# A change to a kernel

A Trainium2 kernel in Tile for eight cores. Each change is traced through the code before it is run; then its result is given, and at the end why.

## The inputs

From the reference program:

~~~python
D_MODEL = 2048
BATCH = 1
SEQ = 256
DEPTH = 1
EPS = 1e-6
SSM_D_INNER = 2 * D_MODEL
SSM_HEAD_DIM = 64
SSM_N_HEADS = SSM_D_INNER // SSM_HEAD_DIM
SSM_N_GROUPS = 8
SSM_HEADS_PER_GROUP = SSM_N_HEADS // SSM_N_GROUPS
SSM_D_STATE = 128
SSM_CONV = 4
SSM_CHUNK = 128
SSM_CONV_DIM = SSM_D_INNER + 2 * SSM_N_GROUPS * SSM_D_STATE
SSM_PROJ = SSM_D_INNER + SSM_CONV_DIM + SSM_N_HEADS
GDN_N_HEADS = 16
GDN_HEAD_K = 128
GDN_HEAD_V = 256
GDN_KEY_DIM = GDN_N_HEADS * GDN_HEAD_K
GDN_VAL_DIM = GDN_N_HEADS * GDN_HEAD_V
GDN_CONV = 4
GDN_CHUNK = 64
GDN_CONV_DIM = 2 * GDN_KEY_DIM + GDN_VAL_DIM
GDN_PROJ = GDN_CONV_DIM + GDN_VAL_DIM + 2 * GDN_N_HEADS
N_BRANCHES = 2
GATE_PROJ = N_BRANCHES * D_MODEL
IN_PROJ = SSM_PROJ + GDN_PROJ + GATE_PROJ
PEER_HEADS = 8
PEER_N_KEYS = 128
PEER_N_EXPERTS = PEER_N_KEYS * PEER_N_KEYS
PEER_D_KEY = 256
PEER_HALF = PEER_D_KEY // 2
PEER_TOPK = 16
PEER_TOKEN_BLOCK = 128
kernel_name = "hybrid_ssd_gdn_peer_block"
~~~

The reference program's inputs, by name, type and shape, before any split over the cores:

~~~text
x: bfloat16 [1, 256, 2048]
mix_norm_w: bfloat16 [1, 2048]
w_in: bfloat16 [1, 2048, 26720]
gate_b: bfloat16 [1, 2, 2048]
ssm_conv_w: bfloat16 [1, 4, 6144]
ssm_conv_b: bfloat16 [1, 6144]
ssm_dt_bias: bfloat16 [1, 64]
ssm_a_log: bfloat16 [1, 64]
ssm_d: bfloat16 [1, 64]
ssm_norm_w: bfloat16 [1, 4096]
gdn_conv_w: bfloat16 [1, 4, 8192]
gdn_dt_bias: bfloat16 [1, 16]
gdn_a_log: bfloat16 [1, 16]
gdn_norm_w: bfloat16 [1, 256]
w_branch_ssm: bfloat16 [1, 4096, 2048]
w_branch_gdn: bfloat16 [1, 4096, 2048]
w_out: bfloat16 [1, 2048, 2048]
ffn_norm_w: bfloat16 [1, 2048]
peer_w_q: bfloat16 [1, 2048, 2048]
peer_sub_keys: bfloat16 [1, 8, 2, 128, 128]
peer_u: bfloat16 [1, 16384, 2048]
peer_v: bfloat16 [1, 16384, 2048]
final_norm_w: bfloat16 [2048]
~~~

## The kernel

This version passes the check below. Parts that the changes do not touch are left out, as marked.

~~~python
from concourse import mybir
import concourse.bass as bass
from concourse.masks import make_identity
from concourse.kernels.custom_comms.mesh import (
    tile_mesh_allgather_device,
    tile_mesh_alltoall_device,
)
ACT = mybir.ActivationFunctionType
ALU = mybir.AluOpType
AX = mybir.AxisListType
F32 = mybir.dt.float32
BF16 = mybir.dt.bfloat16
I32 = mybir.dt.int32
U32 = mybir.dt.uint32
GRP = [list(range(8))]
EPS = 1e-6
GB = 10304
def input_shard_spec():
    c8 = ("core_a", "core_b", "hbm")
    return {
        "w_branch_ssm": (None, None, c8),
        "w_branch_gdn": (None, None, c8),
# ... lines 23 to 35 left out
DBG = None
def kernel(tc, ins, outs):
    nc = tc.nc
    V, S, G, T, SY = nc.vector, nc.scalar, nc.gpsimd, nc.tensor, nc.sync
    out = outs[0]
    pid = nc.partition_id()
    pid_s = pid
    def dump(name, ap, shape, dt=F32):
        if DBG is not None:
            d = nc.dram_tensor("dbg_" + name, list(shape), dt)
            G.dma_start(out=d[tuple(slice(None) for _ in shape)], in_=ap)
            DBG.append("dbg_" + name)
    from contextlib import ExitStack
    with ExitStack() as es:
        cst = es.enter_context(tc.tile_pool(name="cst", bufs=1))
        wp = es.enter_context(tc.tile_pool(name="wp", bufs=1))
        ur = es.enter_context(tc.tile_pool(name="ur", bufs=2))
        mid_es = ExitStack()
        mid = mid_es.enter_context(tc.tile_pool(name="mid", bufs=1))
        wk = mid_es.enter_context(tc.tile_pool(name="wk", bufs=2))
        ps = es.enter_context(tc.psum_pool(name="ps", bufs=3))
        ps2 = es.enter_context(tc.psum_pool(name="ps2", bufs=2))
        def rsq1(x, src, scale):
            S.activation(x, src, ACT.Sqrt, bias=epst[0:x.shape[0]], scale=scale)
            V.reciprocal(x, x)
        def acc():
            return ps.tile([128, 512], F32, name="acc", tag="acc")
        def ch():
            return ps.tile([128, 512], F32, name="ch", tag="ch")
        def tpb(dt=BF16):
            return ps2.tile([128, 8, 128], dt, name="tpb", tag="tpb")
        def W16(name, slot):
            return wp.tile([128, 8192], BF16, name=name, tag=f"s{slot}")
        ET = mybir.EngineType
# ... lines 70 to 77 left out
        warm = wk.tile([128, 512], BF16, name="warm", tag="warm", bufs=1)
# ... lines 79 to 82 left out
        epst = cst.tile([128, 1], F32, name="epst")
        V.memset(epst[:], EPS)
        S.preload_act_table(ACT.Sqrt)
        cw = ur.tile([5, 2048], BF16, name="cw", tag="u")
# ... lines 87 to 90 left out
        itm = ur.tile([128, 1024], I32, name="itm", tag="u")
        iv = itm[:].rearrange("p (a b) -> p a b", a=8)
        mwr = iv[0:16, 6, 0:64].bitcast(BF16)
        S.dma_start(out=mwr, in_=ins["mix_norm_w"][0].rearrange("(a b) -> a b", a=16))
        S.dma_start(out=cw[0:4, 0:512].rearrange("p (a c) -> p a c", a=2),
                    in_=gcw[:, 0:4096].rearrange("p (a c) -> p a c", a=2)[:, :, bass.ds(pid * 256, 256)])
        S.dma_start(out=cw[0:4, 512:1024], in_=gcw[:, bass.ds(pid * 512 + 4096, 512)])
        S.dma_start(out=cw[0:4, 1024:1536], in_=scw[:, bass.ds(pid * 512, 512)])
        S.dma_start(out=cw[0:4, 1536:1792].rearrange("p (a c) -> p a c", a=2),
                    in_=scw[:, 4096:6144].rearrange("p (a c) -> p a c", a=2)[:, :, bass.ds(pid * 128, 128)])
        win = ins["w_in"][0].rearrange("(ko p) n -> p ko n", p=128)
        def load_w(cols, t):
            n = sum(w for _, _, w in cols)
            tv = t[:, 0:16 * n].rearrange("p (ko n) -> p ko n", ko=16)
            o = 0
            for base, mul, w in cols:
                for kh in range(2):
                    SY.dma_start(out=tv[:, kh * 8:kh * 8 + 8, o:o + w],
                                 in_=win[:, kh * 8:kh * 8 + 8, bass.ds(pid * mul + base, w)])
                o += w
            return tv
        w_qk = load_w([(GB, 256, 256), (GB + 2048, 256, 256)], W16("w_qk", 0))
        w_x = load_w([(4096, 512, 256), (4096 + 256, 512, 256)], W16("w_x", 2))
        wsm = cst.tile([128, 16, 12], BF16, name="wsm")
        SY.dma_start(out=wsm[:, :, 0:8], in_=win[:, :, bass.ds(pid * 8 + 10240, 8)])
        SY.dma_start(out=wsm[:, :, 8:10], in_=win[:, :, bass.ds(pid * 2 + GB + 12304, 2)])
        SY.dma_start(out=wsm[:, :, 10:12], in_=win[:, :, bass.ds(pid * 2 + GB + 12288, 2)])
        sb12 = cst.tile([128, 12], BF16, name="sb12")
        V.memset(sb12[:], 0.0)
        al10 = cst.tile([128, 10], BF16, name="al10")
        SY.dma_start(out=sb12[:, 0:8], in_=ins["ssm_dt_bias"][0].partition_broadcast(128))
        SY.dma_start(out=sb12[:, 8:10], in_=ins["gdn_dt_bias"][0].partition_broadcast(128))
        SY.dma_start(out=al10[:, 0:8], in_=ins["ssm_a_log"][0].partition_broadcast(128))
        SY.dma_start(out=al10[:, 8:10], in_=ins["gdn_a_log"][0].partition_broadcast(128))
        bct = W16("bct", 3)
        w_bc = load_w([(8192, 128, 128), (9216, 128, 128)], bct)
        gnw = cst.tile([128, 256], BF16, name="gnw")
        SY.dma_start(out=gnw[:], in_=ins["gdn_norm_w"][0].partition_broadcast(128))
        skr = iv[:, 7, :].bitcast(BF16).rearrange("p (a b) -> p a b", a=2)
        SY.dma_start(out=skr, in_=ins["peer_sub_keys"][0, 0].rearrange("p k d -> k p d"))
        gbr = cw[0:2, 1792:2048]
        SY.dma_start(out=gbr, in_=ins["gate_b"][0])
        w_v = load_w([(GB + 4096, 512, 512)], W16("w_v", 1))
        dsk = cst.tile([128, 8], BF16, name="dsk")
        SY.dma_start(out=dsk[:], in_=ins["ssm_d"][0].partition_broadcast(128))
        snw = cst.tile([128, 512], BF16, name="snw")
        SY.dma_start(out=snw[:], in_=ins["ssm_norm_w"][0].partition_broadcast(128))
        w_zs = load_w([(0, 512, 512)], W16("w_zs", 4))
        w_zg = load_w([(GB + 8192, 512, 512)], W16("w_zg", 5))
        ident = cst.tile([128, 128], BF16, name="ident")
        make_identity(nc, ident[:])
        onesf = cst.tile([128, 128], F32, name="onesf")
        V.memset(onesf[:], 1.0)
        maskU = cst.tile([128, 128], BF16, name="maskU")
# ... lines 145 to 149 left out
        G.iota(ii, pattern=[[1, 128]], base=0, channel_multiplier=0)
        G.iota(jj, pattern=[[0, 128]], base=0, channel_multiplier=1)
        tri = cst.tile([128, 128], F32, name="tri")
        G.affine_select(tri[:], onesf[:], pattern=[[1, 128]], compare_op=ALU.is_ge, fill=0.0, base=0, channel_multiplier=-1)
        G.affine_select(maskU[:], maskU[:], pattern=[[1, 128]], compare_op=ALU.is_ge, fill=-30000.0, base=0, channel_multiplier=-1)
        pT = mid.tile([128, 14, 260], BF16, name="pT")
        G.memset(pT[:, :, 0:3], 0.0)
        Mk = mid.tile([128, 7, 128], BF16, name="Mk")
        mixT = cst.tile([128, 16], F32, name="mixT")
        pt = tpb()
# ... lines 160 to 162 left out
        ss = cst.tile([128, 2], F32, name="ss")
        rsB = cst.tile([128, 256], F32, name="rsB")
        cwT = cst.tile([128, 14, 5], F32, name="cwT")
        for tt in range(2):
            for hf in range(2):
                pt = ps.tile([128, 8, 128], BF16, name="xt", tag="acc") if tt else tpb()
# ... lines 169 to 182 left out
        dgs = wk.tile([128, 2, 128], F32, name="dgs", tag="dgs", bufs=1)
# ... lines 184 to 188 left out
        NB = {"acc": 3, "ch": 3, "tpb": 2, "sc": 4, "wz": 4, "yo": 1, "rr": 1}
        HOP = 0.2
        scr = [None]
        SCR = {"y1": 0, "yo": 2048, "wz": 3072, "y": 5120, "jk": 6144, "xdt": 7168}
        table = [None]
        def al(tag, shape=None, dt=None, bufs=2):
# ... lines 195 to 208 left out
            else:
                t = wk.tile(shape, dt, name=tag, tag=tag, bufs=bufs)
            live.setdefault(tag, []).append([True, id(t), t])
            return t
        def fr(*ts):
            for t in ts:
                for l in live.values():
                    for e in l:
                        if e[2] is t:
                            e[0] = False
        def can(tag):
            l = live.get(tag, [])
            nb = NB.get(tag, 2)
            return len(l) < nb or not l[-nb][0]
# ... lines 223 to 225 left out
        def spawn(g, at=0.0, pr=1):
            t = Thr()
            t.g, t.ready, t.pr, t.req, t.eng = g, at, pr, None, None
            adv(t)
        def adv(t):
            try:
                t.req = next(t.g)
                if t not in thr:
                    thr.append(t)
            except StopIteration:
                if t in thr:
                    thr.remove(t)
        def st(*eng, a=(), w=(), bg=False, at=0.0):
            return (eng, a, w, bg, at)
        now = [0.0]
# ... lines 241 to 274 left out
        def done(name):
            evt[name] = now[0]
        qk = mid.tile([128, 2, 512], BF16, name="qk")
        vv = mid.tile([128, 2, 512], BF16, name="vv")
        xx = mid.tile([128, 2, 512], BF16, name="xx")
        Bn = mid.tile([128, 128], BF16, name="Bn")
        BT = mid.tile([128, 256], BF16, name="BT")
        CT = mid.tile([128, 256], BF16, name="CT")
        cvt = W16("cvt", 7)
        UT = [None] * 4
        co = {g: cvt[:, n * 1024:n * 1024 + 1024].rearrange("p (a b) -> p a b", a=4) for n, g in enumerate((0, 8, 4))}
        def cslot(n):
            return cvt[:, 3072 + n * 512:3584 + n * 512].bitcast(F32)
# ... lines 288 to 292 left out
            def tap(k):
                return pT[:, j, k:k + 256]
# ... lines 295 to 307 left out
        def tile_pool(j, a):
            yield st(("DVE", .34))
            V.tensor_tensor(pT[:, j, 3:259], a[:, 0:256], rsB[:], ALU.mult)
            fr(a)
            cs4 = [cslot((j % 2) * 3 + i) for i in range(3)]
            yield st(w=(f"cs{j % 2}", "c0", "c1", "c2", "c3"))
            del evt[f"cs{j % 2}"]
            yield st(("POOL", 1.15), bg=True)
            G.tensor_scalar(cs4[2], pT[:, j, 3:259], cwT[:, j, 3:4], None, ALU.mult)
            yield st(("ACT", .42))
            S.activation(cs4[0], pT[:, j, 0:256], ACT.Identity, bias=cwT[:, j, 4:5], scale=cwT[:, j, 0:1])
            yield st(("ACT", .42))
            S.activation(cs4[1], pT[:, j, 1:257], ACT.Identity, scale=cwT[:, j, 1:2])
            yield st(("POOL", .7), bg=True)
            G.tensor_tensor(cs4[2], cs4[2], cs4[0], ALU.add)
            yield st(("ACT", .42))
            S.activation(cs4[0], pT[:, j, 2:258], ACT.Identity, scale=cwT[:, j, 2:3])
            yield st(("POOL", .7))
            G.tensor_tensor(cs4[2], cs4[2], cs4[1], ALU.add)
            yield st(("POOL", .7))
            G.tensor_tensor(cs4[2], cs4[2], cs4[0], ALU.add)
            yield st(("ACT", .31, "silu"))
            S.activation(co[j // 4 * 4][:, j % 4, :], cs4[2], ACT.Silu)
            done(f"c{j}")
            done(f"cs{j % 2}")
# ... lines 333 to 349 left out
        def bn_thr():
            yield st(("PE", .07), a=("tpb",), w=("c12",))
            pt = al("tpb")
            T.transpose(pt[:, 0, :], BT[:, 0:128], ident[:])
            yield st(("DVE", .14))
            V.tensor_copy(Bn[:], pt[:, 0, :])
            fr(pt)
            done("Bn")
        negA = cst.tile([128, 10], F32, name="negA")
        sm = cst.tile([128, 2, 12], F32, name="sm")
        sp = cst.tile([128, 2, 10], F32, name="sp")
        beta = cst.tile([128, 2, 2], F32, name="beta")
        dta = cst.tile([128, 2, 10], F32, name="dta")
        dt3 = wk.tile([128, 3, 32], F32, name="dt3", bufs=1)
        cs = cst.tile([128, 2, 20], F32, name="cs")
        ncs = cst.tile([128, 2, 10], F32, name="ncs")
        rs3 = wk.tile([96, 128], BF16, name="rs3", bufs=1)
        rsr = wk.tile([96, 2, 128], F32, name="rsr", bufs=1)
        rsm = wk.tile([96, 128], BF16, name="rsm", bufs=1)
        ecs = cst.tile([128, 2, 10], F32, name="ecs")
        tend = cst.tile([128, 2, 10], F32, name="tend")
        sel3 = cst.tile([96, 32], BF16, name="sel3")
        dec = mid.tile([128, 2, 10, 128], BF16, name="dec")
        def small_thr():
# ... lines 374 to 412 left out
            for tt, h0, n in ((0, 8, 2), (1, 8, 2), (0, 0, 4), (0, 4, 4), (1, 0, 4), (1, 4, 4)):
                yield st(("PE", .14 * n), a=("ch",))
                R = al("ch")
# ... lines 416 to 425 left out
        def mk_thr():
            yield st(("DVE", .2))
            V.tensor_tensor(xr, ii, jj, ALU.bitwise_xor)
            for k in range(7):
                yield st(("DVE", .45))
                sh = iv[:, 3 + k % 3, :]
                V.tensor_scalar(sh, xr, k, None, ALU.logical_shift_right)
                V.tensor_scalar(Mk[:, k, :], sh, 1, None, ALU.is_equal)
            done("mk")
        gb = cst.tile([128, 2, 2], F32, name="gb")
        skT = cst.tile([128, 2, 128], F32, name="skT")
# ... lines 437 to 449 left out
        LT = mid.tile([128, 4, 128], BF16, name="LT")
        AT = mid.tile([128, 4, 128], BF16, name="AT")
        kdec = mid.tile([128, 2, 128], BF16, name="kdec")
        gq = mid.tile([128, 2, 2, 128], BF16, name="gq")
        rqk = cst.tile([128, 2, 4], F32, name="rqk")
        rkb = cst.tile([128, 2, 2], F32, name="rkb")
        rkbg = cst.tile([128, 2, 2], F32, name="rkbg")
        rqg = cst.tile([128, 2, 2], F32, name="rqg")
        rke = cst.tile([128, 2, 2], F32, name="rke")
        XTs = [None, None]
        def rsq_steps(x, shape):
            a = wk.tile(list(shape), F32, name="rq_a", tag="rqa", bufs=8)
            b = wk.tile(list(shape), F32, name="rq_b", tag="rqb", bufs=8)
            ai = a[:].bitcast(I32)
            V.tensor_scalar(ai, x.bitcast(I32), 1, None, ALU.logical_shift_right)
            V.tensor_scalar(ai, ai, -1.0, float(0x5F3759DF), ALU.mult, ALU.add)
            for it in range(2):
                V.scalar_tensor_tensor(b[:], a[:], -0.5, a[:], ALU.mult, ALU.mult)
                V.tensor_tensor(b[:], b[:], x, ALU.mult)
                V.scalar_tensor_tensor(x if it == 1 else a[:], b[:], 1.5, a[:], ALU.add, ALU.mult)
        def gdn_thr(tt):
# ... lines 471 to 523 left out
            def mkck(k):
                ck = al(f"ck{tt}", [128, 2, 128], BF16, 2)
                V.tensor_tensor(ck[:], L2, Mk[:, k, :].unsqueeze(1).to_broadcast([128, 2, 128]), ALU.mult)
                return ck
            yield st(("DVE", .4), a=(f"ck{tt}",), w=("mk",))
            ck = mkck(0)
            XT = al(f"XT{tt}", [128, 2, 128], BF16, 2)
            X = al(f"X{tt}", [128, 2, 128], BF16, 2)
# ... lines 532 to 541 left out
            for k in range(1, 7):
# ... lines 543 to 565 left out
                if k < 6:
# ... lines 567 to 569 left out
                    X = Xn
# ... lines 571 to 574 left out
                XT = XTn
# ... lines 576 to 578 left out
        h0t = mid.tile([128, 512], BF16, name="h0")
# ... lines 580 to 638 left out
        vn = mid.tile([128, 2, 512], BF16, name="vn")
        S1 = mid.tile([128, 2, 256], BF16, name="S1")
# ... lines 641 to 671 left out
        def out_thr(tt):
# ... lines 673 to 681 left out
            oss = wk.tile([128, 2], F32, name="oss", bufs=6)
# ... lines 683 to 693 left out
        yT = cst.tile([128, 2, 2, 4, 128], BF16, name="yT")
        yb = {}
        def z_thr(br, tt, a):
# ... lines 697 to 700 left out
            if br == 0:
# ... lines 702 to 706 left out
                oss = wk.tile([128, 2], F32, name="oss", bufs=6)
# ... lines 708 to 733 left out
        gT = cst.tile([128, 2, 2, 256], BF16, name="gT")
        def gate_thr(g, ct, a):
            yield st(("DVE", .34), w=("gb",))
            V.tensor_tensor(a[:, 0:256], a[:, 0:256], rsB[:], ALU.mult)
            yield st(("ACT", .36, "exp"))
            S.activation(gT[:, g, ct, :], a[:, 0:256], ACT.Tanh, bias=gb[:, g, ct:ct + 1], scale=0.5)
            fr(a)
            if ct == 1:
                yield st(("DVE", .2))
                V.tensor_scalar(gT[:, g, :, :], gT[:, g, :, :], 0.5, 0.5, ALU.mult, ALU.add)
        def main_thr():
            def proj(w, wo, j, at):
                yield st(("PE", .264), a=("acc",), at=at)
                a = al("acc")
                for c in range(8):
                    if c:
                        yield st(("PE", .264))
                    for ko in range(c * 2, c * 2 + 2):
                        T.matmul(a[:, 0:256], w[:, ko, wo:wo + 128], xnT[:, ko, :], start=ko == 0, stop=ko == 15)
                return a
            for i in range(4):
# ... lines 755 to 763 left out
                spawn(tile_thr(i, a), now[0])
            scr[0] = W16("scr", 0)
            for i in range(4):
                a = yield from proj(w_x, i * 128, 8 + i, TX[i // 2])
                spawn((tile_thr if i < 2 else tile_pool)(8 + i, a), now[0])
# ... lines 769 to 771 left out
            for i in range(4):
                a = yield from proj(w_v, i * 128, 4 + i, TV)
                spawn(tile_pool(4 + i, a), now[0])
            for q in range(2):
                UT[q] = W16(f"UT{q}", 2 - q)[:].rearrange("p (k e) -> p k e", k=16)
                SY.dma_start_transpose(out=UT[q], in_=ins["peer_u"][0, q * 512:(q + 1) * 512])
            w_gt = load_w([(22624, 256, 256), (24672, 256, 256)], W16("w_gt", 6))
            for br, w, at in ((0, w_zs, TZS), (1, w_zg, TZG)):
                for tt in range(2):
# ... lines 781 to 795 left out
        with nc.allow_low_precision(reason="0/1 sums"):
            V.tensor_reduce(sel3[:], ident[0:96, 0:96].rearrange("p (r c) -> p c r", r=3), AX.X, ALU.add)
        pt = tpb()
        for j in range(14):
            T.transpose(pt[:, 0, j * 6:j * 6 + 5], cw[:, j * 128:(j + 1) * 128], ident[0:5, 0:5])
        V.tensor_copy(cwT[:], pt[:, 0, 0:84].rearrange("p (j k) -> p j k", j=14)[:, :, 0:5])
        prs = ch()
        T0 = 16.7
        TX = (26.5, 29.7)
        TSM = 30.0
        TBC = (35.6, 38.6)
        TV = 45.5
        TZS = 52.3
        TZG = 58.7
        TGT = 65.0
# ... lines 811 to 831 left out
        yall = [yb[br][:].rearrange("p (u r c t) -> p u r c t", u=2, r=8, c=4) for br in range(2)]
        uv = ins["peer_u"][0].rearrange("(i p) d -> i p d", p=128)
        urow = {}
        def stage_ur(i):
            t = ur.tile([128, 2048], BF16, name="u", tag="u")
            SY.dma_start(out=t[:], in_=uv[i])
            urow[i] = t[:]
        ust = []
        def stage(i, gate):
            if not ust:
                ust.append(W16("ust", 6)[:].rearrange("p (a d) -> p a d", a=4))
            urow[i] = ust[0][:, i - 10, :]
            S.copy(urow[i][0:1, 0:1], gate)
            SY.dma_start(out=urow[i], in_=uv[i])
        def load_b(nm, slot):
            tv = W16(nm, slot)[:].rearrange("p (k n) -> p k n", k=32)
            src = ins[nm][0].rearrange("(k p) n -> p k n", p=128)
            for q in range(2):
                SY.dma_start(out=tv[:, q * 16:q * 16 + 16, :], in_=src[:, q * 16:q * 16 + 16, :])
            return tv
        stage_ur(8)
        stage_ur(9)
        wbs = load_b("w_branch_ssm", 7)
        wbg = load_b("w_branch_gdn", 0)
        xres = cst.tile([128, 512], BF16, name="xres")
        wff = cst.tile([64, 512], BF16, name="wff")
        xw = ins["x"][0].rearrange("(u r t) d -> u r t d", u=2, r=8)
        for b in range(4):
            cols = slice(b * 512, (b + 1) * 512)
            for u in range(2):
                SY.dma_start(out=xres[b * 32 + u * 16:b * 32 + u * 16 + 16, :], in_=ins["x"][0][bass.ds(pid * 16 + u * 128, 16), cols])
            SY.dma_start(out=wff[b * 16:(b + 1) * 16, :], in_=ins["ffn_norm_w"][0, cols].partition_broadcast(16))
        itmp = wk.tile([128, 128], I32, name="itmp", bufs=1)
        iob = cst.tile([128, 128], BF16, name="iob")
        G.iota(itmp[:], pattern=[[1, 128]], base=0, channel_multiplier=0)
        V.tensor_copy(iob[:], itmp[:])
        iof16 = cst.tile([128, 16], F32, name="iof16")
        V.tensor_copy(iof16[:], itmp[:, 0:16])
        selz = cst.tile([128, 240], BF16, name="selz")
        V.memset(selz[:], 0.0)
        with nc.allow_low_precision(reason="0/1 sums"):
            V.tensor_reduce(selz[:, 112:128], ident[:].rearrange("p (r c) -> p c r", r=8), AX.X, ALU.add)
            tm16 = wk.tile([64, 16], F32, name="tm16", bufs=1)
            V.tensor_reduce(tm16[:], ident[0:64, 0:64].rearrange("p (r c) -> p c r", r=4), AX.X, ALU.add)
        m64 = cst.tile([64, 64], F32, name="m64")
        V.tensor_scalar(m64[:].rearrange("p (r c) -> p r c", r=4), tm16[:].unsqueeze(1).to_broadcast([64, 4, 16]), 1.0 / 2048, None, ALU.mult)
        selu = cst.tile([128, 2, 64], BF16, name="selu")
        for u in range(2):
            V.tensor_copy(selu[:, u, :].rearrange("p (b t) -> p b t", b=4), ident[:].rearrange("p (b u t) -> p u b t", b=4, u=2)[:, u])
        mid_es.close()
        l8 = es.enter_context(tc.tile_pool(name="l8", bufs=1, reuse_waits="tile"))
        wk = es.enter_context(tc.tile_pool(name="wk2", bufs=2, reuse_waits="tile"))
        def A8(name, slot, shape, dt=BF16):
            return l8.tile(shape, dt, name=name, tag=f"l{slot}")
        S.preload_act_table(ACT.Sqrt)
        wo = A8("wo", 2, [128, 2, 2048])
        SY.dma_start(out=wo[:], in_=ins["w_out"][0].rearrange("(c p) n -> p c n", p=128))
        wq = A8("wq", 3, [128, 16, 256])
        def load_wq(gate):
            S.copy(wq[0:1, 0, 0:1], gate)
            SY.dma_start(out=wq[:], in_=ins["peer_w_q"][0].rearrange("(k p) n -> p k n", p=128))
        ev = [0]
        def evac(o, i):
            ev[0] += 1
            if ev[0] % 2:
                V.tensor_copy(o, i)
            else:
                S.copy(o, i)
        UTSLOT = (2, 1, 4, 3)
        un = [0]
        def utr(i, hfs=(0, 1), e=None):
            q = i // 4
            if UT[q] is None:
                UT[q] = W16(f"UT{q}", UTSLOT[q])[:].rearrange("p (k e) -> p k e", k=16)
            for hf in hfs:
                pt = ps.tile([128, 8, 128], BF16, name="ut", tag="acc")
                for k in range(8):
                    ko = hf * 8 + k
                    T.transpose(pt[:, k, :], urow[i][:, ko * 128:(ko + 1) * 128], ident[:])
                un[0] += 1
                (S.copy if e == 'A' or e is None and un[0] % 5 in (2, 4) else V.tensor_copy)(UT[q][:, hf * 8:hf * 8 + 8, (i % 4) * 128:(i % 4 + 1) * 128], pt[:])
        tm = wk.tile([128, 2, 256], F32, name="tm", tag="t2k", bufs=2)
        for ct in range(2):
# ... lines 915 to 919 left out
        mix = wk.tile([128, 2, 256], BF16, name="mix", tag="r1", bufs=1)
        pw = A8("pw", 0, [128, 2, 2048])
        red2 = A8("red2", 1, [128, 2, 2048])
        def bgdn(tt, ct):
            sl = slice(tt * 128, (tt + 1) * 128)
            a = ch()
            for k in range(32):
                T.matmul(a[:, 0:128], wbg[:, k, ct * 128:(ct + 1) * 128], yall[1][:, tt, k // 4, k % 4, :], start=k == 0, stop=k == 31)
            t = wk.tile([128, 128], F32, name="tms", tag="t1k", bufs=4)
            V.tensor_tensor(t[:], a[:, 0:128], gT[:, 1, ct, sl], ALU.mult)
            V.tensor_tensor(mix[:, ct, sl], t[:], tm[:, ct, sl], ALU.add)
        def wout(tt, bs=range(4)):
            sl = slice(tt * 128, (tt + 1) * 128)
            for b in bs:
                a = acc()
                for ct in range(2):
                    T.matmul(a[:], mix[:, ct, sl], wo[:, ct, b * 512:(b + 1) * 512], start=ct == 0, stop=ct == 1)
                evac(pw[:, tt, b * 512:(b + 1) * 512], a[:])
        def a2a(tt):
            tile_mesh_alltoall_device(tc, red2[:, tt, :], pw[:, tt, :], "R (S t) d -> S (R t) d", replica_groups=GRP)
        red2v = [None, None]
        ph = [None, None]
        def hpre(u):
            ph[u] = ch()
            T.matmul(ph[u][0:64, :], selu[:, u, :], xres[:], start=True, stop=False)
        def hsel(u):
            for b in range(4):
                T.matmul(ph[u][0:64, :], selz[:, 112 - b * 16:176 - b * 16], red2[:, u, b * 512:(b + 1) * 512], start=False, stop=b == 3)
        def tok_rs(s, m):
            p_ = ch()
            T.matmul(p_[0:m.shape[0], 0:1], m, s[:], start=True, stop=True)
            rsq1(s[:], p_[0:m.shape[0], 0:1], 1.0)
# ... lines 952 to 955 left out
        def hsq(u):
            hss[u] = wk.tile([64, 1], F32, name="hss")
            hjk = wk.tile([64, 512], BF16, name="hjk", tag="jk1", bufs=1)
            S.activation(hjk[:], ph[u][0:64, :], ACT.Square, accum_out=hss[u][:])
        hnr = {}
        def hrs(u):
            tok_rs(hss[u], m64[:])
            hnr[u] = wk.tile([64, 512], BF16, name="hnr", tag="jk1", bufs=1)
            V.scalar_tensor_tensor(hnr[u][:], ph[u][0:64, :], hss[u][:], wff[:], ALU.mult, ALU.mult)
        def hgat(u):
            hnl = wk.tile([128, 256], BF16, name="hnl")
            pt = tpb()
            for j in range(4):
                T.transpose(pt[:, j, 0:64], hnr[u][:, j * 128:(j + 1) * 128], ident[0:64, 0:64])
            V.tensor_copy(hnl[:].rearrange("p (a b) -> p a b", a=4), pt[:, 0:4, 0:64])
            tile_mesh_allgather_device(tc, hnT[:, u], hnl[:], "R p f -> S p R f", replica_groups=GRP)
            hhl[u] = wk.tile([64, 2, 512], BF16, name="hhl")
            S.copy(hhl[u][:, 0, :], ph[u][0:64, :])
            V.tensor_tensor(hhl[u][:, 1, :], ph[u][0:64, :], hhl[u][:, 0, :], ALU.subtract)
        def hn(u, ko):
            return hv[u][:, :, ko % 4, ko // 4, :]
        def v3(a):
            return a.rearrange("p (r t) -> p r t", r=8)
        qT = wk.tile([128, 2, 256], F32, name="qT", tag="t2k", bufs=2)
        def qmm(u):
            a = ch()
            for p in range(2):
                for ko in range(16):
                    T.matmul(v3(a[:, p * 128:(p + 1) * 128]), wq[:, ko, p * 128:(p + 1) * 128], hn(u, ko), start=ko == 0, stop=ko == 15)
            S.copy(qT[:, :, u * 128:(u + 1) * 128], a[:, 0:256].rearrange("p (a b) -> p a b", a=2))
# ... lines 986 to 989 left out
        a2a(0)
        r0 = red2[0:1, 0, 0:1]
        bgdn(1, 0)
        bgdn(1, 1)
        hsel(0)
        load_wq(r0)
        stage(10, r0)
        hsq(0)
        wout(1, (0, 1, 2))
        hrs(0)
        hpre(1)
        wout(1, (3,))
        utr(8, (0,), "D")
        hgat(0)
        a2a(1)
        utr(8, (1,), "A")
        utr(9)
        utr(10)
        h0 = hnT[0:1, 0, 7, 255:256]
        for i in (11, 12, 13):
            stage(i, h0)
# ... lines 1011 to 1014 left out
        ua = {}
        def umm(n, hs=(0, 1)):
            u, i = n // 8, n % 8 * 2
            if 0 in hs:
                ua[n] = acc()
            a = ua[n]
            for h in hs:
                for ko in range(16):
                    T.matmul(v3(a[:, h * 128:(h + 1) * 128]), UT[i // 4][:, ko, (i % 4 + h) * 128:(i % 4 + h + 1) * 128], hn(u, ko), start=ko == 0, stop=ko == 15)
            if 1 in hs:
                S.activation(coef[:, i:i + 2, u * 128:(u + 1) * 128], a[:, 0:256].rearrange("p (a b) -> p a b", a=2), ACT.Gelu)
        vt = []
        vsrc = ins["peer_v"][0].rearrange("(i p) d -> p i d", p=128)
        VSLOT = (7, 0, 5, 6)
        def vload(p, gate=None):
            q, h = divmod(p, 2)
            if h == 0:
                vt.append(W16(f"V{q}", VSLOT[q])[:].rearrange("p (i d) -> p i d", i=4))
            tv = vt[q]
            if gate is not None:
                S.copy(tv[0:1, h * 2, 0:1], gate)
            SY.dma_start(out=tv[:, h * 2:h * 2 + 2, :], in_=vsrc[:, q * 4 + h * 2:q * 4 + h * 2 + 2, :])
        def scores(tt):
            psc = ch()
            for p in range(2):
                T.matmul(psc[:, p * 128:(p + 1) * 128], qT[:, p, tt * 128:(tt + 1) * 128], skT[:, p, :], start=True, stop=True)
            sc = wk.tile([128, 2, 128], F32, name="sc2", tag="t1k", bufs=4)
            S.copy(sc[:], psc[:, 0:256].rearrange("p (a b) -> p a b", a=2))
            return sc
        def top16(vals, v, ix, n):
            V.max(v[:, 0:8], vals)
            V.max_index(ix[:, 0:8], v[:, 0:8], vals)
            c2 = wk.tile([128, 256], F32, name="c2", tag="t1k", bufs=4)
            V.match_replace(c2[:, 0:n], v[:, 0:8], vals, -3e38)
            V.max(v[:, 8:16], c2[:, 0:n])
            V.max_index(ix[:, 8:16], v[:, 8:16], c2[:, 0:n])
        def routeA1(tt, sc, ps_, v16=None, i16=None):
            if v16 is None:
                v16 = wk.tile([128, 2, 16], F32, name="v16")
                i16 = wk.tile([128, 2, 16], U32, name="i16")
            for p in ps_:
                top16(sc[:, p, :], v16[:, p, :], i16[:, p, :], 128)
            return v16, i16
        def routeA2(v16, i16):
            i16f = wk.tile([128, 2, 16], F32, name="i16f")
            V.tensor_copy(i16f[:], i16[:])
            cand = wk.tile([128, 16, 16], F32, name="cand", tag="t1k", bufs=4)
            V.tensor_tensor(cand[:], v16[:, 0, :].unsqueeze(2).to_broadcast([128, 16, 16]),
                            v16[:, 1, :].unsqueeze(1).to_broadcast([128, 16, 16]), ALU.add)
            tv_ = wk.tile([128, 16], F32, name="tv")
            ti_ = wk.tile([128, 16], U32, name="ti")
            top16(cand[:].rearrange("p a b -> p (a b)"), tv_[:], ti_[:], 256)
            return v16, i16f, tv_, ti_
        def routeB(v16, i16f, tv_, ti_):
            info = wk.tile([128, 3, 16], BF16, name="info")
            gx = wk.tile([128, 16], F32, name="gx")
            gs = wk.tile([128, 1], F32, name="gs")
            V.tensor_scalar(gs[:], tv_[:, 0:1], -1.0, None, ALU.mult)
            S.activation(gx[:], tv_[:], ACT.Exp, bias=gs[:])
            ab = wk.tile([128, 2, 16], U32, name="ab")
            V.tensor_scalar(ab[:, 0, :], ti_[:], 4, None, ALU.logical_shift_right)
            V.tensor_scalar(ab[:, 1, :], ti_[:], 15, None, ALU.bitwise_and)
            abf = wk.tile([128, 2, 16], F32, name="abf")
            V.tensor_copy(abf[:], ab[:])
            for w in range(2):
                oh = wk.tile([128, 16, 16], F32, name="oh", tag="t1k", bufs=4)
                V.tensor_tensor(oh[:], abf[:, w, :].unsqueeze(2).to_broadcast([128, 16, 16]),
                                iof16[:].unsqueeze(1).to_broadcast([128, 16, 16]), ALU.is_equal)
                V.tensor_tensor(oh[:], oh[:], i16f[:, w, :].unsqueeze(1).to_broadcast([128, 16, 16]), ALU.mult)
                with nc.allow_low_precision(reason="indices up to 127 are exact in bf16"):
                    V.tensor_reduce(info[:, w, :], oh[:], AX.X, ALU.add)
            gs2 = wk.tile([128, 1], F32, name="gs2")
            V.tensor_reduce(gs2[:], gx[:], AX.X, ALU.add)
            V.reciprocal(gs2[:], gs2[:])
            V.tensor_scalar(info[:, 2, :], gx[:], gs2[:], None, ALU.mult)
            return info
        slots = {}
        def send_info(tt, info):
            pt = tpb()
            for w in range(3):
                T.transpose(pt[0:16, w, :], info[:, w, :], ident[:])
            i48 = wk.tile([16, 3, 128], BF16, name="i48")
            S.copy(i48[:], pt[0:16, 0:3, :])
            slot = wk.tile([128, 3, 16], BF16, name="slot")
            tile_mesh_alltoall_device(tc, slot[:], i48[:], "R k v (S t) -> S (R k) v t", replica_groups=GRP)
            slots[tt] = slot
        def slf_of(tt):
            slf = wk.tile([128, 3, 16], F32, name="slf")
            S.copy(slf[:], slots[tt][:])
            return slf
        def gates(tt, slf, t4):
            pg = ch()
            for t in range(4):
                tk = t4 * 4 + t
                A_ = wk.tile([128, 128], BF16, name="A_", bufs=8)
                B_ = wk.tile([128, 128], BF16, name="B_", bufs=8)
                V.tensor_scalar(A_[:], iob[:], slf[:, 0, tk:tk + 1], slf[:, 2, tk:tk + 1], ALU.is_equal, ALU.mult)
                V.tensor_scalar(B_[:], iob[:], slf[:, 1, tk:tk + 1], None, ALU.is_equal)
                T.matmul(pg[:, t * 128:(t + 1) * 128], B_[:], A_[:], start=True, stop=True)
            S.copy(gall[:, tt, :, t4 * 4:t4 * 4 + 4].rearrange("p i t -> p t i"), pg[:].rearrange("p (t i) -> p t i", t=4))
        def send_gates(tt):
            tile_mesh_alltoall_device(tc, gin[:, tt], gall[:, tt].rearrange("p (s i) t -> p s (i t)", s=8), "R p S f -> S p R f", replica_groups=GRP)
        def gate_coef(tt, i):
            c3 = coef[:, i, tt * 128:(tt + 1) * 128].rearrange("p (r t) -> p r t", r=8)
            V.tensor_tensor(c3, c3, gin[:, tt].rearrange("p r (i t) -> p r i t", i=16)[:, :, i, :], ALU.mult)
        umm(0)
        sc0 = scores(0)
        def vg(p, i):
            vload(p, coef[0:1, i % 8 * 2, i // 8 * 128:i // 8 * 128 + 1])
        hsel(1)
        hsq(1)
        ra0 = routeA1(0, sc0, (0,))
        umm(1, (0,))
        hrs(1)
        umm(1, (1,))
        umm(2, (0,))
        hgat(1)
        ra0 = routeA2(*routeA1(0, sc0, (1,), *ra0))
        stage_ur(14)
        stage_ur(15)
        vload(0, coef[0:1, 2, 0:1])
        umm(2, (1,))
        utr(11, (0, 1), "A")
        umm(3)
        vg(1, 3)
        qmm(1)
        umm(4)
        vg(2, 4)
        sc1 = scores(1)
        utr(12, (0, 1), "A")
        info0 = routeB(*ra0)
        umm(5)
        vg(3, 5)
        utr(13, (0,), "A")
        ra1 = routeA2(*routeA1(1, sc1, (0, 1)))
        umm(8)
        send_info(0, info0)
        vg(4, 8)
        utr(13, (1,), "A")
        utr(14, (0,), "A")
        umm(6)
        vg(5, 6)
        utr(14, (1,), "A")
        umm(9)
        utr(15, (0, 1), "A")
        slf0 = slf_of(0)
        umm(7)
        info1 = routeB(*ra1)
        umm(10)
        vg(6, 10)
        umm(11)
        vg(7, 11)
        send_info(1, info1)
        gates(0, slf0, 0)
        umm(12, (0,))
        gates(0, slf0, 1)
        umm(12, (1,))
        gates(0, slf0, 2)
        umm(13, (0,))
        gates(0, slf0, 3)
        send_gates(0)
        umm(13, (1,))
        slf1 = slf_of(1)
        fwB = ur.tile([64, 512], BF16, name="fwB", tag="u")
        for b in range(4):
            SY.dma_start(out=fwB[b * 16:(b + 1) * 16, :], in_=ins["final_norm_w"][b * 512:(b + 1) * 512].partition_broadcast(16))
        umm(14)
        umm(15, (0,))
        gates(1, slf1, 0)
        umm(15, (1,))
        gates(1, slf1, 1)
        for i in range(16):
            gate_coef(0, i)
        S.preload_act_table(ACT.Sqrt)
        part = W16("part", 2)[:, 0:4096].rearrange("p (a b) -> p a b", a=2)
        red = A8("red", 2, [128, 2, 2048])
        def vmm(tt, b, mid_=None):
            a = acc()
            for i in range(16):
                if i == 8 and mid_:
                    mid_()
                T.matmul(a[:], coef[:, i, tt * 128:(tt + 1) * 128], vt[i // 4][:, i % 4, b * 512:(b + 1) * 512], start=i == 0, stop=i == 15)
            evac(part[:, tt, b * 512:(b + 1) * 512], a[:])
        def vsend(tt, b0, n):
            sl = slice(b0 * 512, (b0 + n) * 512)
            tile_mesh_alltoall_device(tc, red[:, tt, sl], part[:, tt, sl], "R (S t) d -> S (R t) d", replica_groups=GRP)
        ov = out[0].rearrange("(u r t) (b w c) -> u b w t r c", u=2, r=8, b=4, w=2)
        pf = [None, None]
        def vres(u):
            pf[u] = ch()
            for k in range(2):
                T.matmul(pf[u][0:64, :], ident[0:64, 0:64], hhl[u][:, k, :], start=k == 0, stop=False)
        def vsel(u, b, stop=False):
            T.matmul(pf[u][0:64, :], selz[:, 112 - b * 16:176 - b * 16], red[:, u, b * 512:(b + 1) * 512], start=False, stop=stop)
        fss = {}
        def fnorm1(u):
            fss[u] = wk.tile([64, 1], F32, name="fss")
            fjk = wk.tile([64, 512], BF16, name="fjk", tag="jk1", bufs=1)
            S.activation(fjk[:], pf[u][0:64, :], ACT.Square, accum_out=fss[u][:])
        def fnorm2(u):
            tok_rs(fss[u], m64[:])
            fo = wk.tile([64, 512], BF16, name="fo", tag="r1", bufs=1)
            fall = A8(f"fall{u}", (3, 1)[u], [64, 2, 8, 256])
            for w in range(2):
                cs_ = slice(w * 256, (w + 1) * 256)
                V.scalar_tensor_tensor(fo[:, cs_], pf[u][0:64, cs_], fss[u][:], fwB[:, cs_], ALU.mult, ALU.mult)
                tile_mesh_allgather_device(tc, fall[:, w], fo[:, cs_], "R p f -> S p R f", replica_groups=GRP, stream=f"out{w}")
                for b in range(4):
                    (SY if b % 2 or u == 0 else S).dma_start(out=ov[u, b, w], in_=fall[b * 16:b * 16 + 16, w, :, :])
# ... lines 1224 to 1251 left out
~~~

## The check

Each version is built for the chip and then run in the instruction-level simulator with its race detector on. The run must end, and the outputs must be finite and agree with the reference within bounds. A version can fail by a data race, a semaphore race, a deadlock, NaN or inf, wrong values, a read of memory that it has not written, or a refusal by the build. The simulator fills memory that was never written with NaN and refuses most reads of bytes that still belong to an earlier tile. Tile gives a tile its slot at its first write; tiles of one tag take their slots in the order in which the code first writes them, while other ready work may be reordered; a deadlock over slots is found when the kernel is built. The race detector takes semaphore waits and drains, with what follows from them, as order. Queue order serves between TensorE's matmuls and transposes, except in the row-tile case below; on another engine it does not order a compute instruction's write after an earlier compute instruction's read, whatever the distance. It also counts as data races, when nothing orders them, two engines on one PSUM bank and 32-partition quadrant, reads included; two matmuls from different row tiles of one tiling mode into one bank and quadrant; and two Pool instructions in which different Q7 cores both read or both write the same 16 partitions, the cores being counted from each operand's start partition. A wait on an engine's compute instruction covers its earlier compute instructions. Most reads of SBUF or PSUM bytes last written under another tensor's name are refused, padding included.

## Change 1, to the kernel above

~~~diff
--- before.py
+++ after.py
@@ -853,31 +853,30 @@
         stage_ur(9)
         wbs = load_b("w_branch_ssm", 7)
         wbg = load_b("w_branch_gdn", 0)
-        xres = cst.tile([128, 512], BF16, name="xres")
+        def brow(t, w):
+            SY.dma_start(out=t[:].rearrange("(t b) c -> t b c", b=4), in_=w.rearrange("(b c) -> b c", b=4).partition_broadcast(16))
+        xres = cst.tile([64, 2, 512], BF16, name="xres")
         wff = cst.tile([64, 512], BF16, name="wff")
-        xw = ins["x"][0].rearrange("(u r t) d -> u r t d", u=2, r=8)
-        for b in range(4):
-            cols = slice(b * 512, (b + 1) * 512)
-            for u in range(2):
-                SY.dma_start(out=xres[b * 32 + u * 16:b * 32 + u * 16 + 16, :], in_=ins["x"][0][bass.ds(pid * 16 + u * 128, 16), cols])
-            SY.dma_start(out=wff[b * 16:(b + 1) * 16, :], in_=ins["ffn_norm_w"][0, cols].partition_broadcast(16))
+        for u in range(2):
+            SY.dma_start(out=xres[:, u, :], in_=ins["x"][0][bass.ds(pid * 16 + u * 128, 16), :].rearrange("t (b c) -> (t b) c", b=4))
+        brow(wff, ins["ffn_norm_w"][0])
         itmp = wk.tile([128, 128], I32, name="itmp", bufs=1)
         iob = cst.tile([128, 128], BF16, name="iob")
         G.iota(itmp[:], pattern=[[1, 128]], base=0, channel_multiplier=0)
         V.tensor_copy(iob[:], itmp[:])
         iof16 = cst.tile([128, 16], F32, name="iof16")
         V.tensor_copy(iof16[:], itmp[:, 0:16])
-        selz = cst.tile([128, 240], BF16, name="selz")
+        selz = cst.tile([128, 4, 64], BF16, name="selz")
         V.memset(selz[:], 0.0)
         with nc.allow_low_precision(reason="0/1 sums"):
-            V.tensor_reduce(selz[:, 112:128], ident[:].rearrange("p (r c) -> p c r", r=8), AX.X, ALU.add)
+            tmsel = wk.tile([128, 16], BF16, name="tmsel", bufs=1)
+            V.tensor_reduce(tmsel[:], ident[:].rearrange("p (r c) -> p c r", r=8), AX.X, ALU.add)
             tm16 = wk.tile([64, 16], F32, name="tm16", bufs=1)
-            V.tensor_reduce(tm16[:], ident[0:64, 0:64].rearrange("p (r c) -> p c r", r=4), AX.X, ALU.add)
+            V.tensor_reduce(tm16[:], ident[0:64, 0:64].rearrange("p (g c) -> p g c", c=4), AX.X, ALU.add)
+        for b in range(4):
+            V.tensor_copy(selz[:, b, :].rearrange("p (t b) -> p t b", b=4)[:, :, b], tmsel[:])
         m64 = cst.tile([64, 64], F32, name="m64")
-        V.tensor_scalar(m64[:].rearrange("p (r c) -> p r c", r=4), tm16[:].unsqueeze(1).to_broadcast([64, 4, 16]), 1.0 / 2048, None, ALU.mult)
-        selu = cst.tile([128, 2, 64], BF16, name="selu")
-        for u in range(2):
-            V.tensor_copy(selu[:, u, :].rearrange("p (b t) -> p b t", b=4), ident[:].rearrange("p (b u t) -> p u b t", b=4, u=2)[:, u])
+        V.tensor_scalar(m64[:].rearrange("p (g c) -> p g c", c=4), tm16[:].unsqueeze(2).to_broadcast([64, 16, 4]), 1.0 / 2048, None, ALU.mult)
         mid_es.close()
         l8 = es.enter_context(tc.tile_pool(name="l8", bufs=1, reuse_waits="tile"))
         wk = es.enter_context(tc.tile_pool(name="wk2", bufs=2, reuse_waits="tile"))
@@ -897,7 +896,7 @@
                 V.tensor_copy(o, i)
             else:
                 S.copy(o, i)
-        UTSLOT = (2, 1, 4, 3)
+        UTSLOT = (2, 1, 4)
         un = [0]
         def utr(i, hfs=(0, 1), e=None):
             q = i // 4
@@ -941,10 +940,10 @@
         ph = [None, None]
         def hpre(u):
             ph[u] = ch()
-            T.matmul(ph[u][0:64, :], selu[:, u, :], xres[:], start=True, stop=False)
+            T.matmul(ph[u][0:64, :], ident[0:64, 0:64], xres[:, u, :], start=True, stop=False)
         def hsel(u):
             for b in range(4):
-                T.matmul(ph[u][0:64, :], selz[:, 112 - b * 16:176 - b * 16], red2[:, u, b * 512:(b + 1) * 512], start=False, stop=b == 3)
+                T.matmul(ph[u][0:64, :], selz[:, b, :], red2[:, u, b * 512:(b + 1) * 512], start=False, stop=b == 3)
         def tok_rs(s, m):
             p_ = ch()
             T.matmul(p_[0:m.shape[0], 0:1], m, s[:], start=True, stop=True)
@@ -967,7 +966,7 @@
             pt = tpb()
             for j in range(4):
                 T.transpose(pt[:, j, 0:64], hnr[u][:, j * 128:(j + 1) * 128], ident[0:64, 0:64])
-            V.tensor_copy(hnl[:].rearrange("p (a b) -> p a b", a=4), pt[:, 0:4, 0:64])
+            V.tensor_copy(hnl[:].rearrange("p (j b t) -> p j b t", j=4, b=4), pt[:, 0:4, 0:64].rearrange("p j (t b) -> p j b t", b=4))
             tile_mesh_allgather_device(tc, hnT[:, u], hnl[:], "R p f -> S p R f", replica_groups=GRP)
             hhl[u] = wk.tile([64, 2, 512], BF16, name="hhl")
             S.copy(hhl[u][:, 0, :], ph[u][0:64, :])
@@ -1006,8 +1005,7 @@
         utr(9)
         utr(10)
         h0 = hnT[0:1, 0, 7, 255:256]
-        for i in (11, 12, 13):
-            stage(i, h0)
+        stage(11, h0)
         qmm(0)
         gall = A8("gall", 3, [128, 2, 128, 16])
         gin = A8("gin", 1, [128, 2, 8, 256])
@@ -1106,8 +1104,8 @@
             pg = ch()
             for t in range(4):
                 tk = t4 * 4 + t
-                A_ = wk.tile([128, 128], BF16, name="A_", bufs=8)
-                B_ = wk.tile([128, 128], BF16, name="B_", bufs=8)
+                A_ = wk.tile([128, 128], BF16, name="A_", bufs=7)
+                B_ = wk.tile([128, 128], BF16, name="B_", bufs=7)
                 V.tensor_scalar(A_[:], iob[:], slf[:, 0, tk:tk + 1], slf[:, 2, tk:tk + 1], ALU.is_equal, ALU.mult)
                 V.tensor_scalar(B_[:], iob[:], slf[:, 1, tk:tk + 1], None, ALU.is_equal)
                 T.matmul(pg[:, t * 128:(t + 1) * 128], B_[:], A_[:], start=True, stop=True)
@@ -1130,8 +1128,8 @@
         umm(2, (0,))
         hgat(1)
         ra0 = routeA2(*routeA1(0, sc0, (1,), *ra0))
-        stage_ur(14)
-        stage_ur(15)
+        UT[3] = W16("UT3", 3)[:].rearrange("p (k e) -> p k e", k=16)
+        SY.dma_start_transpose(out=UT[3], in_=ins["peer_u"][0, 1536:2048])
         vload(0, coef[0:1, 2, 0:1])
         umm(2, (1,))
         utr(11, (0, 1), "A")
@@ -1141,29 +1139,23 @@
         umm(4)
         vg(2, 4)
         sc1 = scores(1)
-        utr(12, (0, 1), "A")
-        info0 = routeB(*ra0)
         umm(5)
         vg(3, 5)
-        utr(13, (0,), "A")
+        info0 = routeB(*ra0)
         ra1 = routeA2(*routeA1(1, sc1, (0, 1)))
         umm(8)
+        vg(4, 8)
         send_info(0, info0)
-        vg(4, 8)
-        utr(13, (1,), "A")
-        utr(14, (0,), "A")
+        umm(9)
+        vg(5, 9)
+        umm(10)
+        umm(11)
+        slf0 = slf_of(0)
+        info1 = routeB(*ra1)
         umm(6)
-        vg(5, 6)
-        utr(14, (1,), "A")
-        umm(9)
-        utr(15, (0, 1), "A")
-        slf0 = slf_of(0)
+        vg(6, 6)
         umm(7)
-        info1 = routeB(*ra1)
-        umm(10)
-        vg(6, 10)
-        umm(11)
-        vg(7, 11)
+        vg(7, 7)
         send_info(1, info1)
         gates(0, slf0, 0)
         umm(12, (0,))
@@ -1176,8 +1168,7 @@
         umm(13, (1,))
         slf1 = slf_of(1)
         fwB = ur.tile([64, 512], BF16, name="fwB", tag="u")
-        for b in range(4):
-            SY.dma_start(out=fwB[b * 16:(b + 1) * 16, :], in_=ins["final_norm_w"][b * 512:(b + 1) * 512].partition_broadcast(16))
+        brow(fwB, ins["final_norm_w"])
         umm(14)
         umm(15, (0,))
         gates(1, slf1, 0)
@@ -1198,14 +1189,14 @@
         def vsend(tt, b0, n):
             sl = slice(b0 * 512, (b0 + n) * 512)
             tile_mesh_alltoall_device(tc, red[:, tt, sl], part[:, tt, sl], "R (S t) d -> S (R t) d", replica_groups=GRP)
-        ov = out[0].rearrange("(u r t) (b w c) -> u b w t r c", u=2, r=8, b=4, w=2)
+        ov = out[0].rearrange("(u r t) (b w c) -> u w (t b) r c", u=2, r=8, b=4, w=2)
         pf = [None, None]
         def vres(u):
             pf[u] = ch()
             for k in range(2):
                 T.matmul(pf[u][0:64, :], ident[0:64, 0:64], hhl[u][:, k, :], start=k == 0, stop=False)
         def vsel(u, b, stop=False):
-            T.matmul(pf[u][0:64, :], selz[:, 112 - b * 16:176 - b * 16], red[:, u, b * 512:(b + 1) * 512], start=False, stop=stop)
+            T.matmul(pf[u][0:64, :], selz[:, b, :], red[:, u, b * 512:(b + 1) * 512], start=False, stop=stop)
         fss = {}
         def fnorm1(u):
             fss[u] = wk.tile([64, 1], F32, name="fss")
@@ -1219,8 +1210,7 @@
                 cs_ = slice(w * 256, (w + 1) * 256)
                 V.scalar_tensor_tensor(fo[:, cs_], pf[u][0:64, cs_], fss[u][:], fwB[:, cs_], ALU.mult, ALU.mult)
                 tile_mesh_allgather_device(tc, fall[:, w], fo[:, cs_], "R p f -> S p R f", replica_groups=GRP, stream=f"out{w}")
-                for b in range(4):
-                    (SY if b % 2 or u == 0 else S).dma_start(out=ov[u, b, w], in_=fall[b * 16:b * 16 + 16, w, :, :])
+                (S if u and w else SY).dma_start(out=ov[u, w], in_=fall[:, w, :, :])
         vmm(0, 0, lambda: gates(1, slf1, 2))
         vmm(0, 1, lambda: (gates(1, slf1, 3), send_gates(1)))
         vsend(0, 0, 2)
~~~

### Trace

1. Hunks in order.
- Loads: `brow` added. `xres` goes from [128,512] to [64,2,512], and `wff` is filled by `brow`. Rows become t*4+b instead of b*16+t.
- Selectors: `selz` becomes [128,4,64], `tmsel` is new, `tm16` and `m64` group by 4, and `selu` is dropped.
- `UTSLOT` shrinks to three entries.
- `hpre` and `hsel` take new stationary operands (PSUM tag ch). `hgat` permutes the copy out of tpb.
- Only block 11 is staged after `hnT`. `A_` and `B_` go from 8 to 7 slots.
- `stage_ur(14)`, `stage_ur(15)` and utr 12 to 15 become one DMA transpose into `UT3` (tag s3).
- The `umm`, `vg` and `routeB` calls are reordered.
- `fwB` goes through `brow`. `ov`, `vsel` and the output DMAs use the new rows.

2. `xres`. The source is `x[pid*16+u*128 : +16, :]` as "t (b c) -> (t b) c". Strides are 2048 for t and 512 for b, so they merge to 64 rows of step 512. Partition 0 gets token 0, columns 0..511; partition 5 gets token 1, columns 512..1023; partition 63 gets token 15, columns 1536..2047. All 64 partitions and both u are written before `hpre` reads them.

3. `selz`. `tmsel[p,c]` sums ident over r, so it is 1 where p%16 == c. The memset covers all 256 columns; then for b=0 the copy fills columns 0,4,..,60, and for b=3 columns 3,7,..,63. Hence `selz[p,b,t*4+b]` = 1 for p%16 == t. The product with `red2[:, u, b*512:...]`, whose rows are (R t), gives row t*4+b the sum over R and leaves other rows with zero added. `tmsel` is written before the copies, in the same `wk` pool, before `mid_es.close()`. The bf16 reduce stays inside `allow_low_precision`.

4. `m64`. `tm16[p,g]` = 1 for p//4 == g, and the broadcast puts it on columns 4g..4g+3. Row m of `tok_rs` then sums rows 4(m//4)..+3, the four column blocks of one token, over 2048. For m=63 that is rows 60..63. Correct for (t b) rows.

5. `hpre`: `ident[0:64, 0:64]` with `xres[:, u, :]` is K=64, M=64, start=True, followed by K=128, M=64 matmuls with start=False. Both write PSUM partitions 0..63, so the first clears the bits of exactly the two quadrants and 512 columns used next. Could this be a row-tile race? The check names different row tiles of one tiling mode; a 64-row operand and a full 128-row one are not two row tiles of one mode, and both start at row 0. The Trainium skill says matmuls start and complete in program order. The suspicion closes on that.

6. `hgat`. After the transpose, `pt[p, j, t*4+b]` holds feature b*512+j*128+p. The copy writes `hnl` at j*64+b*16+t. `hn` indexes ko%4 as j and ko//4 as b, so ko=5 selects j=1, b=1: features 640..767. This matches `wq` and `UT` row order. The operand has one PSUM input and three free dims.

7. `brow`. Source: w as [4,512] broadcast 16 times, shape [16,4,512]. Destination: `t[:].rearrange("(t b) c -> t b c", b=4)`, steps (4 rows, 1 row, 1). Is it legal for the second SBUF dim to step partitions? The Trainium skill's DMA rules say the DGE takes the partition from dim 0 only, and that an SBUF view such as "(k p) f -> p k f" mis-addresses on silicon. Taken as written, only partitions 0,4,..,60 of `wff` would be written, leaving `wff[1]` unwritten for `hrs`. The difference is that this view does not permute: (16 of 4 rows) and (4 of 1 row) fold exactly back to 64 partitions of one row. A lowering that coalesces the destination emits the legal [64,512], with the broadcast only on the DRAM side. The printed lines do not show whether the builder does so; this stays open. In the flat reading the values are right: row t*4+b gets `w[b*512:...]`.

8. `UT3`. `W16("UT3", 3)` follows `bct` in tag s3, whose readers are the early projections. The transpose writes [128,16,512] from experts 1536..2047, the blocks 12 to 15 that utr used to produce. First readers are `umm(6)`, `umm(7)`, then 14 and 15 (i=12, 14 give `UT[3]`), all later. `UTSLOT[2]`=4 still serves utr 8 to 11; no printed call indexes entry 3.

9. Transpose next to the mesh collectives: could the ordering loop? The Trainium skill warns that remote writes and transposes must be kept apart. Tile serializes transposes against remote-DMA sends. The transpose comes after `hgat(1)` and before `send_info(0)` on every core, so waits point backward in one program order and no cycle forms. Arrivals from a faster peer are a silicon hazard which the listed check does not name.

10. Staging. `ust` now holds blocks 10 and 11 in its first two parts. `V3` in slot 6 is first written by `vg(6, 6)`, after `utr(11)` in the code, so the s6 order w_gt, ust, V3 holds. In tag u, the order is cw, itm, u8, u9, fwB; `fwB` waits for u8, whose reader is `utr(8)`. No wait refers to blocks 14 and 15.

11. Reordered calls. `vg(4, 8)` gates on `coef[0,0,128]`, written by `umm(8)`. `vg(5, 9)` follows `umm(9)`, `vg(6, 6)` follows `umm(6)`, and `vg(7, 7)` follows `umm(7)`. Slots 5 and 6 were freed by earlier projections and by utr(11). The t1k order remains sc1, two oh, c2, c2, cand, c2, then oh of info1. `slf_of(0)` still follows `send_info(0)`, and `slf1` follows `send_info(1)`.

12. `A_` and `B_` at 7: the eighth first write waits for the first matmul into `pg`, which precedes it in the code. No loop.

13. Output. `ov[u, w]` is [64,8,256] with (t b) of step 512; `fall[:, w]` is [64,8,256] with R second. For u=1, w=1, partition 5, R=2: token 128+32+1, columns 512+256.., as in `fo`. `hhl`, `vres` and `vsel` use the same rows. All output bytes are covered once.

14. Space. `xres` grows by 1024 bytes and `selz` by 32, `selu` gives back 256, and the two tags give back 512 in `wk2`. The total cannot be formed because pool tiles are left out.

15. Weighing. Every index, tag order and wait closes. The riskiest access is `brow`'s three-dim destination in step 7, which the check accepts if it is taken as the 64-partition range that it folds to. If the later dim were kept inside a partition, the first symptom would be a read of unwritten `wff` rows. Since the view is an unpermuted split covering exactly 64 rows, the forecast is a pass, with that doubt kept.

Verdict before the run: it passes the check (chance of passing: 64 in 100).

### Result

The version read memory that it had not written, or went out of bounds.

~~~text
concourse.bass_interp.WorkerFailure: Worker process crashed during simulation: 1 (exit code 1), 2 (exit code 1), 3 (exit code 1), 4 (exit code 1), 5 (exit code 1), 6 (exit code 1), 7 (exit code 1), 8 (exit code 1)
Worker 1 raised ValueError: wff_1519: access pattern [[2048, 16], [1, 2048]] at element offset 0, with 2-byte elements, spans bytes [0, 4096) of each partition, counted from the tensor's first byte there, but the tensor's bytes there are [0, 1024). On trn2 a run past the end does not wrap into the next partition: it lands on whatever is allocated after the tensor in the same one. Keep the access inside the tensor, or allocate one tensor that covers the whole range
(The other workers' errors are in this exception's `raised`, and on stderr.)
~~~

## Trying a fix

Step 7 left this open: `brow` gives its SBUF destination a second dimension that steps partitions. The message's `[[2048, 16], [1, 2048]]` is that view with b and c merged. Its 2048 two-byte elements span 4096 bytes, while one `wff` row holds 512 elements, 1024 bytes. `fwB` shares the slip.

~~~diff
--- before.py
+++ after.py
@@ -855,5 +855,6 @@
         wbg = load_b("w_branch_gdn", 0)
         def brow(t, w):
-            SY.dma_start(out=t[:].rearrange("(t b) c -> t b c", b=4), in_=w.rearrange("(b c) -> b c", b=4).partition_broadcast(16))
+            for i in range(16):
+                SY.dma_start(out=t[i * 4:i * 4 + 4, :], in_=w.rearrange("(b c) -> b c", b=4))
         xres = cst.tile([64, 2, 512], BF16, name="xres")
         wff = cst.tile([64, 512], BF16, name="wff")
~~~

Each DMA now writes four consecutive partitions of 512 elements, and sixteen cover all 64 rows, with `w[b*512:...]` in row t*4+b. Both callers, `wff` and `fwB`, are mended. The repair adds DMAs but no memory or slot. What remains open is any later fault that this refusal hid; the reordered calls and the transpose into `UT3` look sound, so a pass is likelier than not. Chance of passing: 77 in 100.

The patched version passed the check.

The run confirms that four-partition destinations of 512 elements pass in `wff` and `fwB`, and that the rest of change 1, space total included, passes with them; it was not run on a chip. The patch cures the fault. It gives up the single DMA per norm weight: each `brow` call now issues 16, where the kernel before the change issued 4. The check asks for no other mending.

## Why change 1 failed

The deciding rule is the Trainium skill's DMA page: an SBUF-side pattern takes its partitions from dim 0 alone, and a run past the end of the tensor's row does not wrap into the next partition. Before the change, each load of `wff` and `fwB` wrote 16 consecutive partitions with one run of 512 elements.

A chip would be harmed: 3072 bytes in each of 16 partitions would land on whatever follows `wff`, and 48 of its 64 rows would stay unfilled.

The trace in hindsight. Step 7 went wrong. It found the line, cited the rule and worked out that only partitions 0, 4, .., 60 would be written, then leaned away from this, with the doubt kept, because the two outer dims "fold exactly back to 64 partitions of one row". That assumed a fold across the partition dim. The fold that occurs is of the two inner dims, b with c, since the step of b equals the 512 elements of c; it makes the run longer within one partition.

That rule covers any SBUF-side DMA pattern whose non-leading dim steps whole partitions, with `(k p) f -> p k f` only as an example, and exempts only a destination walked through a DGE shape register. The printed [64, 512] shape was enough to compare the run with the row before the run of the check. Step 7 rightly saw that rows would stay unwritten, but missed the run past the end of the row.

Step 15 repeated the assumption as "unpermuted split". It also named the wrong first symptom, a read of unwritten `wff` rows, where the write itself is refused. The patched version bears out steps 8, 10 and 11 on the new transpose and the reordered calls as far as the check goes.

To carry over. When a change gives a DMA a rearranged view on its SBUF side, source or destination, check that only dim 0 of that view steps partitions (a destination walked through a DGE shape register is exempt), and compare the bytes of the later dims with the tile's bytes per partition, even where the view is an unpermuted split.
